# A change to a kernel

A Trainium2 kernel in raw Bass. Each change is traced through the code before it is run; then its result is given, and at the end why.

## The inputs

From the reference program:

~~~python
D_MODEL = 1024
BATCH = 1
SEQ = 256
DEPTH = 1
CHUNK = 64
Q_BLOCK = 128
RWKV_WIDTH = D_MODEL // 2
RWKV_HEAD = 64
RWKV_HEADS = RWKV_WIDTH // RWKV_HEAD
DECAY_LORA = 64
AAA_LORA = 64
GATE_LORA = 128
DIFF_WIDTH = D_MODEL - RWKV_WIDTH
DIFF_HEAD = 64
DIFF_HEADS = DIFF_WIDTH // (2 * DIFF_HEAD)
MEM_LEN = 256
XATTN_HEADS = 4
XATTN_HEAD = D_MODEL // XATTN_HEADS
N_EXPERTS = 32
TOP_K = 4
D_FF = D_MODEL
SWIGLU_LIMIT = 7.0
SWIGLU_ALPHA = 1.702
MOE_BLOCK = 256
NORM_EPS = 1e-5
GN_EPS = 64e-5
RWKV_COL_SIZES = (RWKV_WIDTH, RWKV_WIDTH, RWKV_WIDTH, DECAY_LORA, AAA_LORA, GATE_LORA)
SHIFT_COLS = sum(RWKV_COL_SIZES)
IN_COLS = SHIFT_COLS + 3 * DIFF_WIDTH
kernel_name = "hybrid_rwkv7_diffattn_moe_block"
_drawn_inputs = setup_inputs
def setup_inputs(seed: int = 0) -> dict:
    key = jax.random.key(seed)
    ks = iter(jax.random.split(key, 40))
    L, D, E, F = DEPTH, D_MODEL, N_EXPERTS, D_FF
    nrm = lambda shape, s: jax.random.normal(next(ks), shape, jnp.float32) * s
    ratio = jnp.linspace(0.0, 1.0, RWKV_WIDTH, dtype=jnp.float32)
    return {
        "x": nrm((BATCH, SEQ, D), 1.0),
        "mem": nrm((BATCH, MEM_LEN, D), 1.0),
        "norm1_g": 1.0 + nrm((L, D), 0.02),
        "w_in": nrm((L, D, IN_COLS), D ** -0.5),
        "mu_shift": jax.random.uniform(next(ks), (L, SHIFT_COLS), jnp.float32),
        "w0": (-6.5 + 5.0 * ratio ** 0.9)[None, :] + nrm((L, RWKV_WIDTH), 0.1),
        "w2": nrm((L, DECAY_LORA, RWKV_WIDTH), 0.1 * DECAY_LORA ** -0.5),
        "a0": nrm((L, RWKV_WIDTH), 0.1),
        "a2": nrm((L, AAA_LORA, RWKV_WIDTH), AAA_LORA ** -0.5),
        "g2": nrm((L, GATE_LORA, RWKV_WIDTH), GATE_LORA ** -0.5),
        "k_k": 0.85 + nrm((L, RWKV_WIDTH), 0.02),
        "k_a": 1.0 + nrm((L, RWKV_WIDTH), 0.02),
        "r_k": nrm((L, RWKV_HEADS, RWKV_HEAD), 0.1),
        "lnx_g": 1.0 + nrm((L, RWKV_WIDTH), 0.02),
        "lnx_b": nrm((L, RWKV_WIDTH), 0.02),
        "lam_q1": nrm((L, DIFF_HEAD), 0.1),
        "lam_k1": nrm((L, DIFF_HEAD), 0.1),
        "lam_q2": nrm((L, DIFF_HEAD), 0.1),
        "lam_k2": nrm((L, DIFF_HEAD), 0.1),
        "subln_g": 1.0 + nrm((L, 2 * DIFF_HEAD), 0.02),
        "w_out": nrm((L, D, D), D ** -0.5),
        "norm2_g": 1.0 + nrm((L, D), 0.02),
        "mem_norm_g": 1.0 + nrm((L, D), 0.02),
        "wq_x": nrm((L, D, D), D ** -0.5),
        "wkv_x": nrm((L, D, 2 * D), D ** -0.5),
        "wo_x": nrm((L, D, D), D ** -0.5),
        "norm3_g": 1.0 + nrm((L, D), 0.02),
        "router_w": nrm((L, D, E), D ** -0.5),
        "router_b": nrm((L, E), 0.01),
        "moe_w1": nrm((L, E, D, 2 * F), D ** -0.5),
        "moe_b1": nrm((L, E, 2 * F), 0.01),
        "moe_w2": nrm((L, E, F, D), F ** -0.5),
        "moe_b2": nrm((L, E, D), 0.01),
        "final_g": 1.0 + nrm((D,), 0.02),
    }
def setup_inputs(seed=0):
    import zlib
    import numpy as np
    out = dict(_drawn_inputs(seed))
    spreads = {}
    factors = {'w2': 4.234,
     'k_k': 4.781,
     'k_a': 2.906,
     'lnx_g': 2.67,
     'norm2_g': 5.141,
     'mem_norm_g': 4.244,
     'moe_b1': 38.543,
     'moe_b2': 44.625,
     'final_g': 8.089,
     'norm3_g': 3.971,
     'router_b': 8.0}
    for name, (base, spread) in spreads.items():
        noise = np.random.default_rng([zlib.crc32(name.encode()), seed]).standard_normal(out[name].shape)
        drawn = base * np.exp(spread * noise) if base else spread * noise
        out[name] = __import__('jax').numpy.asarray(drawn.astype(out[name].dtype))
    for name, factor in factors.items():
        out[name] = (out[name] * factor).astype(out[name].dtype)
    return out
~~~

## The kernel

This version passes the check below. Parts that the changes do not touch are left out, as marked.

~~~python
import itertools
from contextlib import ExitStack
import concourse.bass as bass
from concourse import mybir
F32 = mybir.dt.float32
BF16 = mybir.dt.bfloat16
I32 = mybir.dt.int32
U32 = mybir.dt.uint32
ALU = mybir.AluOpType
ACT = mybir.ActivationFunctionType
AX = mybir.AxisListType
P = 128
T = 256
NT = T // P
D = 1024
KC = D // P
# ... lines 17 to 23 left out
E = 32
# ... lines 25 to 32 left out
XSCALE = (D // XH) ** -0.5
DSCALE = 64 ** -0.5
NEG_EXP_HALF = -0.6065306597126334
SLOT = 2048
RING = 12
PRE = 3
UNIT = 4 * SLOT
# ... lines 40 to 44 left out
WCOL = 256
BLK = 64
PASSES = T // BLK
ROWS = [("norm1_g", KC), ("mu_shift", SHIFT // P), ("w0", 4), ("a0", 4), ("k_k", 4), ("k_a", 4), ("r_k", 4),
        ("lnx_g", 4), ("lnx_b", 4), ("norm2_g", KC), ("mem_norm_g", KC), ("norm3_g", KC), ("subln_g", 1)]
ROW = {}
NROWS = 0
for _name, _n in ROWS:
    ROW[_name] = NROWS
    NROWS += _n
PRE_CHUNKS = {}
for _w, _m, _ns in (("in", "w_in", (2, 3, 6, 0, 1, 4, 5, 7, 8, 9, 10, 11, 12)), ("kv", "wkv_x", (0, 1, 2, 3, 4, 5)),
# ... lines 57 to 63 stand in the diff
        def sb(name, shape, dt=F32):
            return ctx.enter_context(nc.sbuf_tensor(name, shape, dt))
        sems = {}
        def sem(name):
            if name not in sems:
                sems[name] = ctx.enter_context(nc.semaphore(name))
            return sems[name]
        ring = sb("ring", [P, RING, SLOT])
        NF = 25088
        arena = sb("arena", [P, NF])
        ps = ctx.enter_context(nc.psum_tensor("ps", [P, 8, 512], F32))
        def cut(at, *shape):
            n = 1
            for s in shape:
                n *= s
            assert at + n <= NF
            v = arena[:, at:at + n]
            if len(shape) == 2:
                v = v.rearrange("p (a b) -> p a b", a=shape[0])
            if len(shape) == 3:
                v = v.rearrange("p (a b c) -> p a b c", a=shape[0], b=shape[1])
            if len(shape) == 4:
                v = v.rearrange("p (a b c d) -> p a b c d", a=shape[0], b=shape[1], c=shape[2])
            return v
        def side(slot, *shape):
            v = ring[:, slot:RING, :].rearrange("p a b -> p (a b)")
# ... lines 90 to 100 left out
        H0, XT0, E0, P0, AR0, BT0, KT0, BK0, GT0, QD0 = 0, 2048, 4096, 11264, 14848, 16896, 17920, 18944, 20992, 22016
        h = cut(H0, NT, D)
        xT = cut(XT0, KC, T)
        lw, cs, aa, kk, t1, t2 = (cut(E0 + 1024 * n, NP, T) for n in range(6))
        t3 = cut(QD0 + 2048, NP, T)
        pT = cut(P0, SHIFT // P, T)
# ... lines 107 to 110 left out
        xs = cut(BK0, NT, D)
# ... lines 112 to 123 left out
        kmT = side(10, KC, T)
        memT = side(3, KC, T)
        memN = side(4, NT, D)
        vm = side(11, NT, D)
# ... lines 128 to 131 left out
        Yn = cut(P0 + 1024, NT, RW)
# ... lines 133 to 136 left out
        atT = [cut(P0 + 2048 + 512 * n, 512) for n in range(2)]
# ... lines 138 to 141 left out
        dsq = cut(P0 + 3072, 512)
        osq = side(11, P)
        squares = cut(P0, D)
        sd = cut(P0 + 3072, NP, HD)
        bv = rT
        qx = cut(E0, KC, T)
        x2T = cut(E0 + 2048, KC, T)
        oT = cut(E0 + 2048, KC, T)
        px = [cut(P0 + 1024 * n, 2, 2, T) for n in range(XH // 2)]
        pxT = [cut(AR0 + 1024 * n, NT, 2, T) for n in range(XH // 2)]
        x3T = cut(E0, KC, T)
# ... lines 153 to 158 left out
        M0 = P0
        xe, xeT, gg, sg, ll, yy = (cut(M0 + 512 * n, 512) for n in range(6))
        ac, acT = sg, gg
        sel = cut(M0 + 3072, NT, BLK)
        selg = cut(M0 + 3200, NT, P)
        GT = cut(M0 + 3456, T)
        onehot = cut(M0 + 3712, BLK)
        post = cut(M0 + 3776, NT, PASSES + 1, E)
        gate = cut(M0 + 4096, NT, E)
        mask = cut(M0 + 4160, NT, E)
        fing = cut(M0 + 4480, D)
        flat = lambda v: v.rearrange("p a b -> p (a b)")
        units = [flat(ring[:, 4 * u:4 * u + 4, :]) for u in range(3)] + [cut(XT0, UNIT), cut(BT0, UNIT)]
# ... lines 172 to 175 left out
        iota = sb("iota", [P, P])
# ... lines 177 to 181 left out
        identE = sb("identE", [P, E + 1])
        prm = sb("prm", [P, NROWS])
        rws = sb("rws", [P, KC, E])
# ... lines 185 to 189 left out
        st = sb("st", [P, 64])
# ... lines 191 to 307 left out
        def begin(pe, name):
# ... lines 309 to 311 left out
            return ps[:, b, :]
        def done(ins, name):
            ins.then_inc(filled[where[name][0]], 1)
        def product(eng, name):
            b, k = where[name]
            eng.wait_ge(filled[b], k)
            return ps[:, b, :]
        def drain(ins, name):
            ins.then_inc(drained[where[name][0]], 1)
        def taken(eng, name):
            b, k = where[name]
            eng.wait_ge(drained[b], k)
        landed = [sem(f"slot{s}_landed") for s in range(PRE)]
# ... lines 325 to 331 stand in the diff
        def rows_dma(eng, rows):
            for name, n in rows:
                src = a[name]
                src = src[0].rearrange("h n -> (h n)") if name == "r_k" else src[0]
                eng.dma_start(prow[ROW[name]:ROW[name] + n, :], src.rearrange("(r p) -> r p", p=P)).then_inc(sem("rows_in"), 16)
        block = ctx.enter_context(nc.Block())
        @block.sync
        def _(sp):
            for i in range(NT):
                sp.dma_start(h[:, i, :], a["x"][0, i * P:(i + 1) * P, :]).then_inc(sem(f"x{i}_in"), 16)
            rows_dma(sp, ROWS[7:])
            w1v, w2v = a["moe_w1"], a["moe_w2"]
            H = UNIT // 2
            def unit(n, half=None):
                e, t = n // PER, n % PER
                src, dst = (w1v[e, t] if t < 2 else w2v[e]), units[n % SLOTS]
                return (dst, src) if half is None else (dst[:, half * H:(half + 1) * H], src[:, half * H:(half + 1) * H])
            def load(n, half=None):
                sp.dma_start(*unit(n, half)).then_inc(unit_landed[n % SLOTS], 16)
            def released(n, half=1):
                e, t = n // PER, n % PER
                if t == 0:
                    sp.wait_ge(eused, 3 * e + half + 1)
                elif half == 0:
                    sp.wait_ge(eused, 3 * e + t + 1)
# ... lines 357 to 367 stand in the diff
                    sp.dma_start(lora[0:64, :], a["w2"][0]).then_inc(sem("lora_in"), 16)
                    sp.dma_start(lora[64:128, :], a["a2"][0]).then_inc(sem("lora_in"), 16)
                    sp.dma_start(g2s[:, :], a["g2"][0]).then_inc(sem("lora_in"), 16)
                    sp.dma_start(rws[:, :, :], a["router_w"][0].rearrange("(k p) e -> p k e", p=P)).then_inc(sem("router_in"), 16)
                    sp.dma_start(rbs[:, :], a["router_b"].to_broadcast([P, E])).then_inc(sem("router_in"), 16)
                    for m, name in enumerate(("lam_q1", "lam_k1", "lam_q2", "lam_k2")):
                        sp.dma_start(lamv[:, m, :], a[name].to_broadcast([P, HD])).then_inc(sem("lam_in"), 16)
                if n >= ORDER.index("out0") + PRE and early:
                    if n == ORDER.index("out0") + PRE:
                        sp.wait_ge(sem("mixers_through"), 1)
                        sp.wait_ge(sem("yT_ready"), NT)
                    load(early.pop(0))
            assert not early
            sp.wait_ge(sem("yy_ready"), 1)
            for c in range(2):
                sp.dma_start(yy[c * BLK:c * BLK + E, :], a["moe_b2"][0][:, c * 512:(c + 1) * 512]).then_inc(sem("b2_in"), 16)
            sp.wait_ge(sem("cross_through"), 1)
            load(2)
            product(sp, "kv7")
            product(sp, "wo2")
            product(sp, "wo3")
            load(0)
            for g in range(4):
                sp.dma_start(b1a[g * E:(g + 1) * E, :], a["moe_b1"][0][:, g * 512:(g + 1) * 512]).then_inc(sem("b1_in"), 16)
            sp.dma_start(fing[:, :], a["final_g"].unsqueeze(0).to_broadcast([P, D])).then_inc(sem("fing_in"), 16)
            product(sp, "logit1")
            load(3)
            def load_last():
                for n in range(UNITS_ALL - PER, UNITS_ALL):
                    yield n
                    load(n, 0)
                    sp.dma_start(*unit(n, 1)).then_inc(sem(f"last{n % PER}_rest_landed"), 16)
            for n in range(SLOTS, UNITS_ALL - PER):
                if n in SPLIT:
# ... lines 402 to 404 left out
                    sp.dma_start(*unit(n, 1)).then_inc(sem(f"unit{n}_rest_landed"), 16)
# ... lines 406 to 410 left out
            sp.wait_ge(sem("npass_ready"), 1)
            np_ = sp.value_load(npass[0:1, 0:1], min_val=1, max_val=PASSES)
            with sp.If(np_ > 1):
                with sp.Fori(1, np_) as q:
                    sp.wait_ge(sem("yy_filled"), q * E)
                    def released_again(n):
                        e, t = n // PER, n % PER
                        if t == 0:
                            sp.wait_ge(eused, q * (3 * E) + (3 * e + 2))
                        else:
                            sp.wait_ge(sem("hid_filled" if t == 1 else "yy_filled"), q * E + (e + 1))
                    for n in range(UNITS_ALL - PER):
                        if n >= SLOTS:
                            released_again(n - SLOTS)
# ... lines 425 to 436 stand in the diff
            n = [0]
            def link(ins):
                n[0] += 1
                ins.then_inc(sem("pool_step"), 1)
                pool.wait_ge(sem("pool_step"), n[0])
            link(g.memset(ident[:, :], 0.0))
            link(g.affine_select(out=ident[:, :], in_=ident[:, :], compare_op=ALU.not_equal, fill=1.0, base=0,
                                 pattern=[[-1, P]], channel_multiplier=1))
            pool.sem_inc(sem("ident_ready"), 1)
# ... lines 446 to 470 left out
            link(g.iota(iota[:, :].rearrange("p (a b) -> p a b", a=2), [[0, 2], [1, BLK]], base=0, channel_multiplier=0,
                        allow_small_or_imprecise_dtypes=True))
            link(g.iota(iotaE[:, :], [[1, E]], base=0, channel_multiplier=0, allow_small_or_imprecise_dtypes=True))
# ... lines 474 to 481 left out
            link(g.memset(identE[:, :], 0.0))
            for q in range(4):
                link(g.affine_select(out=identE[:, 0:E], in_=identE[:, 0:E], compare_op=ALU.not_equal, fill=1.0, base=-q * E,
                                     pattern=[[-1, E]], channel_multiplier=1))
                link(g.affine_select(out=identE[:, E:E + 1], in_=identE[:, E:E + 1], compare_op=ALU.not_equal, fill=1.0, base=-q * E,
# ... lines 487 to 494 left out
        def _(act):
# ... lines 496 to 502 left out
            def sumsq(src, col):
                for i in range(NT):
                    link(s.activation(squares[:, :], src[:, i, :], ACT.Square, accum_out=st[:, col + i:col + i + 1]))
                act.sem_inc(sem("stat_ready"), 1)
            act.wait_ge(sem("ones_ready"), 1)
            link(s.activation(st[:, 63:64], ones[:, 0:1], ACT.Square))
            for i in range(NT):
                act.wait_ge(sem(f"x{i}_in"), 16)
                link(s.activation(squares[:, :], h[:, i, :], ACT.Square, accum_out=st[:, 2 + i:3 + i]))
# ... lines 512 to 571 left out
            for m in range(2):
                copy(vd[:, :, m * WCOL:(m + 1) * WCOL], f"in{11 + m}", two)
# ... lines 574 to 586 left out
            def exps(u):
# ... lines 588 to 592 left out
                for c in range(2):
                    src = ps[:, where[f"sc{u}{c}"][0], :]
                    for m, hh in enumerate(heads):
# ... lines 596 to 603 left out
            def head_outputs(u):
# ... lines 605 to 608 left out
                for hh in heads:
                    link(s.activation(osq[:, :], odn[:, i, hh * P:(hh + 1) * P], ACT.Square,
                                      accum_out=st[:, 8 + 4 * i + hh:9 + 4 * i + hh]))
# ... lines 612 to 633 left out
            for i in range(NT):
                for hh in range(DH):
                    link(s.activation(odn[:, i, hh * P:(hh + 1) * P], odn[:, i, hh * P:(hh + 1) * P], ACT.Copy,
                                      scale=st[:, 8 + 4 * i + hh:9 + 4 * i + hh]))
# ... lines 638 to 641 left out
            for i in range(NT):
                o = product(act, f"odT{i}")
                drain(s.activation(xT[:, NP:KC, i * P:(i + 1) * P], four(o), ACT.Copy, scale=lam[:, 5:6]), f"odT{i}")
            act.wait_ge(sem("centred_ready"), 1)
            for hh in range(NH):
                link(s.activation(osq[:, 0:HD], Yn[:, 0, hh * HD:(hh + 1) * HD], ACT.Square, accum_out=st[:, 16 + hh:17 + hh]))
            act.sem_inc(sem("ysq_ready"), 1)
            copy(kmT[:, 6:8, :], "kv3", two)
            for m in range(2):
                copy(vm[:, :, m * WCOL:(m + 1) * WCOL], f"kv{4 + m}", two)
# ... lines 652 to 660 left out
            copy(vm[:, :, 2 * WCOL:3 * WCOL], "kv6", two)
            for m in range(4):
                copy(qx[:, 2 * m:2 * m + 2, :], f"wq{m}", two)
            for m in range(XH // 2):
                for i in range(NT):
                    act.wait_ge(sem("xmax_ready"), 2 * m + i + 1)
                    src = two(ps[:, where[f"xs{m}{i}"][0], :])
                    for q in range(2):
                        col = 4 * m + 2 * i + q
                        ins = s.activation(px[m][:, i, q, :], src[:, q, :], ACT.Exp, scale=st[:, 36 + i:37 + i], bias=xst[:, col:col + 1],
# ... lines 671 to 674 left out
            copy(vm[:, :, 3 * WCOL:4 * WCOL], "kv7", two)
# ... lines 676 to 684 left out
            act.wait_ge(sem("sums_opened"), 4)
            for b in range(4):
                s.activation(ps[:, b, :], h[:, b // 2, b % 2 * 512:(b % 2 + 1) * 512], ACT.Copy).then_inc(sem("sums_begun"), 1)
            product(act, "gateT")
            s.activation(GT[:, :], ps[:, where["gateT"][0], 0:T], ACT.Copy).then_inc(sem("GT_ready"), 1)
            act.wait_ge(sem("xe_filled"), 1)
            s.activation(xe[:, :], ps[:, 6, :], ACT.Copy).then_inc(sem("xe_ready"), 1)
            act.wait_ge(sem("npass_ready"), 1)
            np_ = act.value_load(npass[0:1, 0:1], min_val=1, max_val=PASSES)
# ... lines 694 to 702 stand in the diff
                act.wait_ge(sem("acT_filled"), it + 1)
                s.activation(acT[:, :], ps[:, 7, :], ACT.Copy).then_inc(sem("acT_ready"), 1)
            with act.Fori(0, np_) as q:
# ... lines 706 to 717 stand in the diff
                    act.wait_ge(sem("scaled_by_gain"), 2)
                s.activation(cut(P0 + i * D, D), ps[:, 2 * i:2 * i + 2, :].rearrange("p a b -> p (a b)"), ACT.Square,
                             accum_out=st[:, 32 + i:33 + i]).then_inc(sem("out_stat_ready"), 1)
            act.wait_ge(sem("out_rstd_ready"), 2)
# ... lines 722 to 727 stand in the diff
            def weights(label):
                n = ORDER.index(label)
                pe.wait_ge(landed[n % PRE], 16 * (n // PRE + 1))
                return ring[:, n % PRE, :].rearrange("p (k n) -> p k n", k=KC)
            def turned_parts(label, src):
                w = weights(label)
                o = begin(pe, label)
                for q in range(2):
                    for k in range(KC):
                        ins = t.matmul(o[:, q * T:(q + 1) * T], w[:, k, q * P:(q + 1) * P], src[:, k, :],
                                       start=(k == 0), stop=(k == KC - 1))
                        if k == KC // 2 - 1:
# ... lines 740 to 747 left out
            def natural(label, src, before=lambda i: None):
                w = weights(label)
                o = begin(pe, label)
                for i in range(NT):
                    before(i)
                    for k in range(KC):
                        ins = t.matmul(o[:, i * WCOL:(i + 1) * WCOL], src[:, k, i * P:(i + 1) * P], w[:, k, :],
                                       start=(k == 0), stop=(k == KC - 1))
                done(ins, label)
            def turn4(name, srcs):
                o = begin(pe, name)
                for q, v in enumerate(srcs):
# ... lines 760 to 845 left out
            def scores(u):
# ... lines 847 to 849 left out
                for m, hh in enumerate(heads):
# ... lines 851 to 858 left out
            def values(u):
                i, heads = UNITS[u]
                oo = begin(pe, f"od{u}")
                taken(pe, f"at{u}")
                for m, hh in enumerate(heads):
                    for kb in range(i + 1):
                        ins = t.matmul(oo[:, m * P:(m + 1) * P], atT[u % 2][:, (m * (i + 1) + kb) * P:(m * (i + 1) + kb + 1) * P],
                                       vd[:, kb, hh * P:(hh + 1) * P], start=(kb == 0), stop=(kb == i))
                done(ins, f"od{u}")
# ... lines 868 to 1026 left out
            def router(q):
                for i in range(NT):
                    taken(pe, f"h2T{2 * i + q}")
                for i in range(NT):
                    for k in range(4 * q, 4 * q + 4):
                        ins = t.matmul(logits[i][:, 0:E], x3T[:, k, i * P:(i + 1) * P], rws[:, k, :], start=(k == 0),
                                       stop=(k == KC - 1))
# ... lines 1034 to 1041 left out
            for b in range(4):
                t.matmul(ps[:, b, :], ident[:, :].bitcast(BF16)[:, 0:P], masks[:, :, :].rearrange("p a b -> p (a b)").bitcast(BF16)[:, 0:512],
# ... lines 1044 to 1051 left out
            def gather():
                for i in range(NT):
                    for c in range(2):
                        ins = t.matmul(ps[c * BLK:(c + 1) * BLK, 6, :], sel[:, i, :], h[:, i, c * 512:(c + 1) * 512],
                                       start=(i == 0), stop=(i == NT - 1), skip_group_check=True)
                ins.then_inc(sem("xe_filled"), 1)
            def gather_turn():
                for m in range(4):
                    ins = t.transpose(ps[:, 6, m * P:(m + 1) * P], xe[:, m * P:(m + 1) * P], ident[:, :])
                ins.then_inc(sem("xeT_filled"), 1)
            def gate_turn():
                for i in range(NT):
                    ins = t.transpose(ps[:, 7, i * P:(i + 1) * P], selg[:, i, :], ident[:, :])
                ins.then_inc(sem("GT_filled"), 1)
            def scatter():
                for i in range(NT):
                    for c in range(2):
                        rows = slice(c * BLK, (c + 1) * BLK)
                        ins = t.matmul(ps[:, 2 * i + c, :], GT[rows, i * P:(i + 1) * P], yy[rows, :], start=False, stop=False,
# ... lines 1071 to 1074 left out
            pe.wait_ge(sem("sel_ready"), 2)
            gather()
            pe.wait_ge(sem("gates_ready"), 1)
            o = begin(pe, "gateT")
            for i in range(NT):
                ins = t.transpose(o[:, i * P:(i + 1) * P], selg[:, i, :], ident[:, :])
# ... lines 1081 to 1084 left out
            np_ = pe.value_load(npass[0:1, 0:1], min_val=1, max_val=PASSES)
            taken(pe, "h2T2")
            pe.wait_ge(sem("GT_ready"), 1)
# ... lines 1088 to 1090 left out
            def expert(it, j, landings, q_, last=False):
                def arrived(t):
                    n = PER * j + t
                    pe.wait_ge(unit_landed[n % SLOTS], landings[n % SLOTS] * 16 + (n // SLOTS * 16 + 16))
                    if n in SPLIT:
                        pe.wait_ge(sem(f"unit{n}_rest_landed"), 16)
                    return units[n % SLOTS]
                def rest_arrived(t):
                    if last:
                        pe.wait_ge(sem(f"last{t}_rest_landed"), q_ * 16 + 16)
                def move():
                    pe.wait_ge(sem("GT_ready"), it + 1)
                    pe.wait_ge(sem("yy_ready"), it + 1)
# ... lines 1104 to 1111 stand in the diff
                pe.wait_ge(sem("onehot_ready"), it + 1)
                pe.wait_ge(sem("lin_read"), it + 1)
                for b in range(2):
                    for c in range(2):
                        g = slice((2 * b + c) * E, (2 * b + c + 1) * E)
                        t.matmul(ps[c * BLK:(c + 1) * BLK, 4 + b, :], onehot[g, :], b1a[g, :], start=True, stop=False,
                                 tile_position=((2 * b + c) * E, c * BLK), skip_group_check=True)
                pe.wait_ge(sem("xeT_ready"), it + 1)
                for u in range(2):
                    w = arrived(u)
                    for k in range(4 * u, 4 * u + 4):
                        for b in range(2):
                            for c in range(2):
                                f0 = (k % 4) * SLOT + b * F + c * 512
                                col = (k % 4) * P + (k // 4) * BLK
                                ins = t.matmul(ps[c * BLK:(c + 1) * BLK, 4 + b, :], xeT[:, col:col + BLK], w[:, f0:f0 + 512],
                                               start=False, stop=(k == KC - 1), skip_group_check=True)
                        if k in (1, 3):
# ... lines 1130 to 1148 stand in the diff
                for k in range(KC):
                    col = (k % 4) * P + (k // 4) * BLK
                    for c in range(2):
                        f0 = k * D + c * 512
                        ins = t.matmul(ps[c * BLK:(c + 1) * BLK, 7, :], acT[:, col:col + BLK], w[:, f0:f0 + 512],
                                       start=(k == 0), stop=(k == KC - 1), skip_group_check=True)
                    if k == 3:
# ... lines 1156 to 1161 stand in the diff
            with pe.Fori(0, np_) as q_:
                with pe.Fori(0, E // TURN) as r:
                    landings = landings_before(q_, r * PER)
                    first = pe.snap(q_ * E + r * TURN)
                    for j in range(TURN):
                        expert(pe.snap(first + j) if j else first, j, landings, q_)
                landings = landings_before(q_, E // TURN * PER)
                for j in range(E % TURN):
                    expert(pe.snap(q_ * E + (E // TURN * TURN + j)), j, landings, q_, j == E % TURN - 1)
            n_it = pe.snap(np_ * E)
            pe.wait_ge(sem("GT_ready"), n_it + 1)
            pe.wait_ge(sem("yy_ready"), n_it + 1)
            for i in range(NT):
                for c in range(2):
                    rows = slice(c * BLK, (c + 1) * BLK)
                    t.matmul(ps[:, 2 * i + c, :], GT[rows, i * P:(i + 1) * P], yy[rows, :], start=False, stop=True,
                             skip_group_check=True).then_inc(sem("sum_ready"), 1)
        @block.vector
        def _(dve):
# ... lines 1181 to 1191 left out
            def rsqrt(y, x, s1, s2):
                link(v.tensor_scalar(s1, x, -0.5, None, ALU.mult))
                link(v.tensor_scalar(y.bitcast(I32), x.bitcast(I32), -0.5, 1597463007.0, ALU.mult, ALU.add))
                for _ in range(3):
                    link(v.tensor_tensor(s2, y, y, ALU.mult))
                    link(v.tensor_tensor(s2, s2, s1, ALU.mult))
                    link(v.scalar_tensor_tensor(out=y, in0=s2, scalar=1.5, in1=y, op0=ALU.add, op1=ALU.mult))
            def rstd(c0, c1, width, eps):
                x = st[:, c0:c1]
                link(v.tensor_scalar(x, x, 1.0 / width, eps, ALU.mult, ALU.add))
                rsqrt(x, x, wk[:, 0:c1 - c0], wk[:, 32:32 + c1 - c0])
# ... lines 1203 to 1208 left out
            for i in range(NT):
                dve.wait_ge(sem("x_stat_ready"), i + 1)
                rstd(2 + i, 3 + i, D, EPS)
                v.tensor_scalar(xs[:, i, :], h[:, i, :], st[:, 2 + i:3 + i], None, ALU.mult).then_inc(sem("x_scaled"), 1)
# ... lines 1213 to 1217 left out
            link(v.tensor_scalar(mu1[:, :], prm[:, ROW["mu_shift"]:ROW["mu_shift"] + 14], -1.0, 1.0, ALU.mult, ALU.add))
# ... lines 1219 to 1221 left out
            rstd(0, 2, D, EPS)
            for i in range(NT):
                v.tensor_scalar(memN[:, i, :], memN[:, i, :], st[:, i:i + 1], None, ALU.mult).then_inc(sem("mem_scaled"), 1)
            dve.wait_ge(sem("const_ready"), 1)
            shifts = [0]
            def shift(m):
# ... lines 1228 to 1230 left out
                for q in range(2):
                    j = 2 * m + q
                    mu = prm[:, ROW["mu_shift"] + j:ROW["mu_shift"] + j + 1]
                    ins = v.scalar_tensor_tensor(out=pT[:, j, 1:T], in0=src[:, q, 0:T - 1], scalar=mu, in1=pT[:, j, 1:T],
                                                 op0=ALU.mult, op1=ALU.add)
# ... lines 1236 to 1250 left out
            link(v.tensor_scalar(pT[:, 13, :], pT[:, 13, :], 0.5, 0.5, ALU.mult, ALU.add))
# ... lines 1252 to 1265 left out
            link(v.tensor_scalar(lw[:, :, :], lw[:, :, :], 1.0, 0.5 * NEG_EXP_HALF, ALU.add, ALU.mult))
            for j in range(NP):
                ins = v.tensor_tensor_scan(cs[:, j, :], keep[:, :], lw[:, j, :], 0.0, ALU.mult, ALU.add)
# ... lines 1269 to 1277 left out
            link(v.tensor_scalar(aa[:, :, :], aa[:, :, :], 0.5, 0.5, ALU.mult, ALU.add))
# ... lines 1279 to 1289 left out
            for j in range(NP):
                ins = v.tensor_tensor(t34[:, j], tail[:, j, :].unsqueeze(2).to_broadcast([P, NCH, CH]), cs4[:, j], ALU.subtract)
            link(ins)
            dve.sem_inc(sem("rest_ready"), 1)
            for j in range(NP):
                link(v.tensor_scalar(KT[:, j, :], aa[:, j, :], 1.0, pr("k_a", j), ALU.subtract, ALU.mult))
                link(v.scalar_tensor_tensor(out=kT[:, j, :], in0=KT[:, j, :], scalar=1.0, in1=kT[:, j, :], op0=ALU.add, op1=ALU.mult))
# ... lines 1297 to 1367 left out
            for q in range(4):
                i, h0 = q // 2, 4 * (q % 2)
                o = four(product(dve, f"z3{q}"))
                drain(v.tensor_tensor(Zf[:, i, h0:h0 + 4, :], o, Z1[:, i, h0:h0 + 4, :], ALU.add), f"z3{q}")
            for i in range(NT):
                o = four(product(dve, f"Rh{i}"))
                drain(v.tensor_tensor(RhT[:, :, i * P:(i + 1) * P], o, AR[:, :, i, 1, :], ALU.add), f"Rh{i}")
# ... lines 1375 to 1399 left out
            for c in range(1, NCH - 1):
                taken(dve, f"PP{c}")
                link(v.tensor_tensor(sd[:, :, :], St[:, c, :, :], dec[:, :, c:c + 1].to_broadcast([P, NP, HD]), ALU.mult))
                link(v.tensor_tensor(sd[:, :, :], sd[:, :, :], PhiPsi[:, c, :, HD:P], ALU.add))
                for q in range(2):
                    rows = slice(q * HD, (q + 1) * HD)
                    o = product(dve, f"S{c}{q}")[rows, 0:NP * HD].rearrange("p (j k) -> p j k", j=NP)
                    dlink(v.tensor_tensor(St[rows, c + 1, :, :], o, sd[rows, :, :], ALU.add), f"S{c}{q}")
# ... lines 1408 to 1419 left out
            link(v.reduce_sum(st[:, 24:32], dsq[:, :].rearrange("p (h k) -> p h k", h=NH), AX.X))
            dve.wait_ge(sem("ysq_ready"), 1)
            rstd(16, 32, HD, GN_EPS)
            for i in range(NT):
                yv = Yn[:, i, :].rearrange("p (h k) -> p h k", h=NH)
                link(v.tensor_tensor(yv, yv, st[:, 16 + 8 * i:24 + 8 * i].unsqueeze(2).to_broadcast([P, NH, HD]), ALU.mult))
                dve.sem_inc(sem("yn_ready"), 1)
            o = four(product(dve, "ynT0"))
            for j in range(NP):
                ins = v.tensor_scalar(xT[:, j, 0:P], o[:, j, :], pr("lnx_g", j), pr("lnx_b", j), ALU.mult, ALU.add)
# ... lines 1430 to 1432 left out
            for i in range(NT):
                tok = slice(i * P, (i + 1) * P)
                taken(dve, f"ynT{i}")
                link(v.tensor_tensor(xT[:, 0:NP, tok], xT[:, 0:NP, tok], bv[:, :, tok], ALU.add))
# ... lines 1437 to 1443 left out
            def residual(w, s, dst, g):
                for m in range(4):
                    o = two(product(dve, f"{w}{m}"))
                    hv = h[:, :, m * WCOL:(m + 1) * WCOL]
                    dlink(v.tensor_tensor(hv, o, hv, ALU.add), f"{w}{m}")
# ... lines 1449 to 1453 left out
            v.memset(yy[:, :], 0.0).then_inc(sem("yy_ready"), 1)
            link(v.memset(selg[:, :, :], 0.0))
            residual("out", "h1", x2T, "norm2_g")
            dve.wait_ge(sem("stat_ready"), 2)
            rstd(4, 6, D, EPS)
            link(v.tensor_scalar(st[:, 36:38], st[:, 4:6], XSCALE, None, ALU.mult))
            link(v.tensor_scalar(st[:, 38:40], st[:, 4:6], -XSCALE, None, ALU.mult))
            for m in range(XH // 2):
                for i in range(NT):
# ... lines 1463 to 1465 left out
                    link(v.tensor_scalar(xst[:, col:col + 2], xst[:, col:col + 2], st[:, 38 + i:39 + i], None, ALU.mult))
                    dve.sem_inc(sem("xmax_ready"), 1)
            for m in range(XH // 2):
                for i in range(NT):
# ... lines 1470 to 1472 left out
                    link(v.tensor_tensor(px[m][:, i, :, :], px[m][:, i, :, :], xst[:, col:col + 2].unsqueeze(2).to_broadcast([P, 2, T]), ALU.mult))
# ... lines 1474 to 1485 left out
            rstd(6, 8, D, EPS)
            dve.sem_inc(sem("lin_read"), 1)
            v.tensor_copy(onehot[:, :], identE[:, 0:1].to_broadcast([P, BLK])).then_inc(sem("onehot_ready"), 1)
            dve.wait_ge(sem("router_in"), 32)
            for i in range(NT):
                drain(v.scalar_tensor_tensor(out=lg[:, i, :], in0=product(dve, f"logit{i}")[:, 0:E], scalar=st[:, 6 + i:7 + i],
                                             in1=rbs[:, :], op0=ALU.mult, op1=ALU.add), f"logit{i}")
# ... lines 1493 to 1503 left out
            for i in range(NT):
                ins = v.tensor_tensor(picks[:, i, :, :], iotaE[:, :].unsqueeze(1).to_broadcast([P, TOPK, E]),
                                      rt[:, 32 + 8 * i:36 + 8 * i].unsqueeze(2).to_broadcast([P, TOPK, E]), ALU.is_equal)
# ... lines 1507 to 1512 left out
            link(v.tensor_tensor(ex, ex, rt[:, 20:22].unsqueeze(2).to_broadcast([P, NT, TOPK]), ALU.mult))
            for i in range(NT):
                ins = v.tensor_tensor(picks[:, i, :, :], picks[:, i, :, :],
                                      rt[:, 24 + 4 * i:28 + 4 * i].unsqueeze(2).to_broadcast([P, TOPK, E]), ALU.mult)
            link(ins)
            link(v.reduce_sum(gate[:, :, :], picks[:, :, :, :].rearrange("p i k e -> p i e k"), AX.X))
            v.tensor_copy(selg[:, :, :].rearrange("p i (q c) -> p i q c", q=2)[:, :, :, 0:E],
                          gate[:, :, :].unsqueeze(2).to_broadcast([P, NT, 2, E])).then_inc(sem("gates_ready"), 1)
            o = product(dve, "pos")
            link(v.scalar_tensor_tensor(out=queue[:, :, :], in0=o[:, 0:NT * E].rearrange("p (i e) -> p i e", i=NT), scalar=1.0,
                                        in1=mask[:, :, :], op0=ALU.add, op1=ALU.mult))
            link(v.tensor_scalar(post[:, :, 0, :], queue[:, :, :], -1.0, None, ALU.add))
            postv = [post[:, i, :, :].rearrange("p k e -> p (k e)") for i in range(NT)]
            for i in range(NT):
                v.tensor_scalar(sel[:, i, :], iota[:, 0:BLK], postv[i][:, 0:1], st[:, 6 + i:7 + i], ALU.is_equal, ALU.mult).then_inc(sem("sel_ready"), 1)
            link(v.reduce_max(rt[0:1, 48:49], o[0:1, 2 * E:3 * E], AX.X))
            link(v.tensor_scalar(rt[0:1, 49:50], rt[0:1, 48:49], float(BLK), 1.0, ALU.is_gt, ALU.add))
            for k in range(2, PASSES):
                link(v.tensor_scalar(rt[0:1, 50:51], rt[0:1, 48:49], float(k * BLK), None, ALU.is_gt))
                link(v.tensor_tensor(rt[0:1, 49:50], rt[0:1, 49:50], rt[0:1, 50:51], ALU.add))
            dlink(v.tensor_copy(npass[0:1, 0:1], rt[0:1, 49:50]), "pos")
            dve.sem_inc(sem("npass_ready"), 1)
            for k in range(1, PASSES + 1):
                ins = v.tensor_scalar(post[:, :, k, :], queue[:, :, :], -1.0 - BLK * k, None, ALU.add)
            link(ins)
            r = ROW["norm3_g"]
            gains = prm[:, r:r + KC].rearrange("p (c m) -> p m c", c=2).unsqueeze(3).to_broadcast([P, 4, 2, BLK])
            def take_block():
                v.tensor_tensor(xeT[:, :].rearrange("p (m c t) -> p m c t", m=4, c=2),
                                ps[:, 6, :].rearrange("p (m c t) -> p m c t", m=4, c=2), gains, ALU.mult).then_inc(sem("xeT_ready"), 1)
# ... lines 1543 to 1574 stand in the diff
                dve.wait_ge(sem("sum_ready"), 3 + c)
                v.tensor_tensor(h[:, 1, cols], ps[:, 2 + c, :], fing[:, cols], ALU.mult).then_inc(sem("scaled_by_gain"), 1)
            def out_rstd(i):
                dve.wait_ge(sem("out_stat_ready"), i + 1)
                x, y, s2 = st[:, 34 + i:35 + i], st[:, 36 + i:37 + i], st[:, 38 + i:39 + i]
                link(v.tensor_scalar(x, st[:, 32 + i:33 + i], -0.5 / D, -0.5 * EPS, ALU.mult, ALU.add))
                link(v.tensor_scalar(y.bitcast(I32), x.bitcast(I32), -0.5, 519526879.0, ALU.mult, ALU.add))
                for _ in range(3):
                    link(v.scalar_tensor_tensor(out=s2, in0=y, scalar=y, in1=x, op0=ALU.mult, op1=ALU.mult))
                    link(v.scalar_tensor_tensor(out=y, in0=s2, scalar=1.5, in1=y, op0=ALU.add, op1=ALU.mult))
# ... lines 1585 to 1588 left out
            for c in range(2):
                cols = slice(c * 512, (c + 1) * 512)
                v.scalar_tensor_tensor(out=h[:, 0, cols], in0=ps[:, c, :], scalar=y, in1=fing[:, cols], op0=ALU.mult,
                                       op1=ALU.mult).then_inc(sem("y0_ready"), 1)
_INS = ["x", "mem", "norm1_g", "w_in", "mu_shift", "w0", "w2", "a0", "a2", "g2", "k_k", "k_a", "r_k", "lnx_g", "lnx_b",
        "lam_q1", "lam_k1", "lam_q2", "lam_k2", "subln_g", "w_out", "norm2_g", "mem_norm_g", "wq_x", "wkv_x", "wo_x",
        "norm3_g", "router_w", "router_b", "moe_w1", "moe_b1", "moe_w2", "moe_b2", "final_g"]
def kernel(**inputs):
    import numpy as _np
    import concourse.bacc as _bacc
    from concourse import mybir as _mybir
# ... lines 1600 to 1606 stand in the diff
    for name in _INS:
        v = _np.asarray(inputs[name])
        v = _np.ascontiguousarray(packed[name](v) if name in packed else v)
        arrays[f"in_{name}"] = v
        aps[name] = nc.dram_tensor(f"in_{name}", v.shape, _mybir.dt.from_np(v.dtype), kind="ExternalInput").ap()
    out = nc.dram_tensor("out_0", (1, T, D), F32, kind="ExternalOutput").ap()
    program(nc, aps, out)
    r = _run(nc, [arrays], core_ids=[0])
    return r.results[0]["out_0"]
~~~

## The check

Each version is built for the chip and then run in the instruction-level simulator with its race detector on. The run must end, and the outputs must be finite and agree with the reference within bounds. A version can fail by a data race, a semaphore race, a deadlock, NaN or inf, wrong values, a read of memory that it has not written, or a refusal by the build. The simulator fills memory that was never written with NaN and refuses most reads of bytes that still belong to an earlier tile. The race detector takes semaphore waits and drains, with what follows from them, as order. Queue order serves between TensorE's matmuls and transposes, except in the row-tile case below; on another engine it does not order a compute instruction's write after an earlier compute instruction's read, whatever the distance. It also counts as data races, when nothing orders them, two engines on one PSUM bank and 32-partition quadrant, reads included; two matmuls from different row tiles of one tiling mode into one bank and quadrant; and two Pool instructions in which different Q7 cores both read or both write the same 16 partitions, the cores being counted from each operand's start partition. A wait on an engine's compute instruction covers its earlier compute instructions. Most reads of SBUF or PSUM bytes last written under another tensor's name are refused, padding included.

## Change 1, to the kernel above

~~~diff
--- before.py
+++ after.py
@@ -57,7 +57,7 @@
                     ("out", "w_out", range(4)), ("kv", "wkv_x", (6,)), ("wq", "wq_x", range(4)), ("kv", "wkv_x", (7,)),
                     ("wo", "wo_x", range(4))):
     for _n in _ns:
-        PRE_CHUNKS[f"{_w}{_n}"] = (_m, _n * WCOL)
+        PRE_CHUNKS[f"{_w}{_n}"] = (_m, _n)
 ORDER = list(PRE_CHUNKS)
 def program(nc, a, out):
     with ExitStack() as ctx:
@@ -325,7 +325,6 @@
         unit_landed = [sem(f"unit{u}_landed") for u in range(SLOTS)]
         uses = [len(range(u, UNITS_ALL, SLOTS)) for u in range(SLOTS)]
         eused = sem("expert_units_used")
-        mats = {n: a[n][0] for n in ("wkv_x", "w_in", "w_out", "wq_x", "wo_x")}
         def gbc(name, n0, n):
             r = ROW[name] + n0
             return prm[:, r:r + n].unsqueeze(2).to_broadcast([P, n, P])
@@ -357,11 +356,10 @@
                 else:
                     sp.wait_ge(sem("hid_filled" if t == 1 else "yy_filled"), e + 1)
             early = [1, 4]
-            for n, (w, c0) in enumerate(PRE_CHUNKS.values()):
+            for n, (w, part) in enumerate(PRE_CHUNKS.values()):
                 if n >= PRE:
                     product(sp, ORDER[n - PRE])
-                sp.dma_start(ring[:, n % PRE, :].rearrange("p (k n) -> p k n", k=KC),
-                             mats[w][:, c0:c0 + WCOL].rearrange("(k p) n -> p k n", p=P)).then_inc(landed[n % PRE], 16)
+                sp.dma_start(ring[:, n % PRE, :], a[w][part]).then_inc(landed[n % PRE], 16)
                 if n == 1:
                     sp.dma_start(memN[:, :, :], a["mem"][0].rearrange("(i p) d -> p i d", p=P)).then_inc(sem("mem_in"), 16)
                 if n == 2:
@@ -425,12 +423,11 @@
                         load(n)
                     for n in load_last():
                         released_again(n - SLOTS)
-            for i in range(NT):
-                for c in range(2):
-                    sp.wait_ge(sem(f"y{i}_ready"), c + 1)
-                    sp.dma_start(out[0, i * P:(i + 1) * P, c * 512:(c + 1) * 512], h[:, i, c * 512:(c + 1) * 512])\
-                      .then_inc(sem("out_written"), 16)
-            sp.wait_ge(sem("out_written"), 64)
+            for c in range(2):
+                sp.wait_ge(sem("y0_ready"), c + 1)
+                sp.dma_start(out[0, 0:P, c * 512:(c + 1) * 512], h[:, 0, c * 512:(c + 1) * 512]).then_inc(sem("out_written"), 16)
+            sp.wait_ge(sem("out_written"), 32)
+            sp.wait_ge(sem("out1_written"), 16)
         @block.gpsimd
         def _(pool):
             g = nc.gpsimd
@@ -694,9 +691,10 @@
             def sigmoid(it):
                 act.wait_ge(sem("gate_ready"), it + 1)
                 s.activation(sg[:, :], gg[:, :], ACT.Sigmoid, scale=1.702).then_inc(sem("sig_ready"), 1)
-            def take_gathered(it):
+            def take_gates(it):
                 act.wait_ge(sem("GT_filled"), it + 1)
                 s.activation(GT[:, :], ps[:, 7, 0:T], ACT.Copy).then_inc(sem("GT_ready"), 1)
+            def take_gathered(it):
                 act.wait_ge(sem("xe_filled"), it + 2)
                 s.activation(xe[:, :], ps[:, 6, :], ACT.Copy).then_inc(sem("xe_ready"), 1)
             def take_turned(it):
@@ -706,12 +704,14 @@
                 with act.Fori(0, E - 1) as e:
                     it = act.snap(q * E + e)
                     sigmoid(it)
+                    take_gates(it)
                     take_gathered(it)
                     take_turned(it)
                 it = act.snap(q * E + (E - 1))
+                sigmoid(it)
+                take_gates(it)
+                take_turned(it)
                 take_gathered(it)
-                sigmoid(it)
-                take_turned(it)
             for i in range(NT):
                 act.wait_ge(sem("sum_ready"), 2 * i + 2)
                 if i == 1:
@@ -722,6 +722,8 @@
             for c in range(2):
                 hv = h[:, 1, c * 512:(c + 1) * 512]
                 s.activation(hv, hv, ACT.Copy, scale=st[:, 37:38]).then_inc(sem("y1_ready"), 1)
+            act.wait_ge(sem("y1_ready"), 2)
+            act.dma_start(out[0, P:2 * P, :], h[:, 1, :]).then_inc(sem("out1_written"), 16)
         @block.tensor
         def _(pe):
             t = nc.tensor
@@ -1104,8 +1106,6 @@
                     scatter()
                     pe.wait_ge(sem("selg_ready"), it * 2 + 2)
                     gate_turn()
-                    pe.wait_ge(sem("sel_ready"), it * 2 + 4)
-                    gather()
                 def turn_gathered():
                     pe.wait_ge(sem("xe_ready"), it + 2)
                     gather_turn()
@@ -1130,19 +1130,20 @@
                             ins.then_inc(eused, 1)
                         if k in (1, 5):
                             rest_arrived(u)
-                    if last and u == 0:
-                        move()
                 ins.then_inc(sem("hid_filled"), 1)
-                if last:
-                    turn_gathered()
-                else:
-                    move()
+                move()
+                if not last:
+                    pe.wait_ge(sem("sel_ready"), it * 2 + 4)
+                    gather()
                 pe.wait_ge(sem("GT_ready"), it + 2)
                 pe.wait_ge(sem("ac_ready"), it + 1)
                 for m in range(4):
                     ins = t.transpose(ps[:, 7, m * P:(m + 1) * P], ac[:, m * P:(m + 1) * P], ident[:, :])
                 ins.then_inc(sem("acT_filled"), 1)
-                if not last:
+                if last:
+                    pe.wait_ge(sem("sel_ready"), it * 2 + 4)
+                    gather()
+                else:
                     turn_gathered()
                 pe.wait_ge(sem("acT_ready"), it + 1)
                 w = arrived(2)
@@ -1156,6 +1157,8 @@
                         ins.then_inc(eused, 1)
                         rest_arrived(2)
                 ins.then_inc(sem("yy_filled"), 1)
+                if last:
+                    turn_gathered()
             def landings_before(q_, turns):
                 a, b = (pe.snap(q_ * uses[s] + turns) for s in (0, 1))
                 return [a] + [b] * (SLOTS - 1)
@@ -1543,32 +1546,38 @@
             dve.wait_ge(sem("xeT_filled"), 1)
             take_block()
             np_ = dve.value_load(npass[0:1, 0:1], min_val=1, max_val=PASSES)
-            with dve.Fori(0, np_) as q_:
-                with dve.Fori(0, E) as e:
-                    it = dve.snap(q_ * E + e)
-                    dve.wait_ge(sem("GT_ready"), it + 1)
-                    for i in range(NT):
-                        v.tensor_scalar(selg[:, i, :], iota[:, :], postv[i][:, bass.ds(it, 1)], gate[:, i, bass.ds(e, 1)],
-                                        ALU.is_equal, ALU.mult).then_inc(sem("selg_ready"), 1)
-                    dve.wait_ge(sem("xe_filled"), it + 1)
-                    for i in range(NT):
-                        v.tensor_scalar(sel[:, i, :], iota[:, 0:BLK], postv[i][:, bass.ds(it + 1, 1)], st[:, 6 + i:7 + i], ALU.is_equal, ALU.mult)\
-                            .then_inc(sem("sel_ready"), 1)
-                    dve.wait_ge(sem("hid_filled"), it + 1)
-                    v.tensor_scalar(gg[:, :], ps[:, 4, :], 7.0, None, ALU.min).then_inc(sem("gate_ready"), 1)
-                    v.tensor_scalar(ll[:, :], ps[:, 5, :], 7.0, -7.0, ALU.min, ALU.max).then_inc(sem("lin_read"), 1)
-                    v.tensor_copy(onehot[:, :], identE[:, bass.ds(e + 1, 1)].to_broadcast([P, BLK])).then_inc(sem("onehot_ready"), 1)
-                    dve.wait_ge(sem("lin_read"), it + 2)
-                    dve.wait_ge(sem("gate_ready"), it + 1)
-                    v.scalar_tensor_tensor(out=ll[:, :], in0=ll[:, :], scalar=1.0, in1=gg[:, :], op0=ALU.add, op1=ALU.mult)\
-                        .then_inc(sem("swi_step"), 1)
-                    dve.wait_ge(sem("swi_step"), it + 1)
-                    dve.wait_ge(sem("sig_ready"), it + 1)
-                    v.tensor_tensor(ac[:, :], ll[:, :], sg[:, :], ALU.mult).then_inc(sem("ac_ready"), 1)
+            def expert(it, e, last=False):
+                dve.wait_ge(sem("GT_ready"), it + 1)
+                for i in range(NT):
+                    v.tensor_scalar(selg[:, i, :], iota[:, :], postv[i][:, bass.ds(it, 1)], gate[:, i, bass.ds(e, 1)],
+                                    ALU.is_equal, ALU.mult).then_inc(sem("selg_ready"), 1)
+                dve.wait_ge(sem("xe_filled"), it + 1)
+                for i in range(NT):
+                    v.tensor_scalar(sel[:, i, :], iota[:, 0:BLK], postv[i][:, bass.ds(it + 1, 1)], st[:, 6 + i:7 + i], ALU.is_equal, ALU.mult)\
+                        .then_inc(sem("sel_ready"), 1)
+                dve.wait_ge(sem("hid_filled"), it + 1)
+                v.tensor_scalar(gg[:, :], ps[:, 4, :], 7.0, None, ALU.min).then_inc(sem("gate_ready"), 1)
+                v.tensor_scalar(ll[:, :], ps[:, 5, :], 7.0, -7.0, ALU.min, ALU.max).then_inc(sem("lin_read"), 1)
+                v.tensor_copy(onehot[:, :], identE[:, bass.ds(e + 1, 1)].to_broadcast([P, BLK])).then_inc(sem("onehot_ready"), 1)
+                dve.wait_ge(sem("lin_read"), it + 2)
+                dve.wait_ge(sem("gate_ready"), it + 1)
+                v.scalar_tensor_tensor(out=ll[:, :], in0=ll[:, :], scalar=1.0, in1=gg[:, :], op0=ALU.add, op1=ALU.mult)\
+                    .then_inc(sem("swi_step"), 1)
+                dve.wait_ge(sem("swi_step"), it + 1)
+                dve.wait_ge(sem("sig_ready"), it + 1)
+                v.tensor_tensor(ac[:, :], ll[:, :], sg[:, :], ALU.mult).then_inc(sem("ac_ready"), 1)
+                if not last:
                     dve.wait_ge(sem("xeT_filled"), it + 2)
                     take_block()
-                    dve.wait_ge(sem("yy_filled"), it + 1)
-                    v.tensor_copy(yy[:, :], ps[:, 7, :]).then_inc(sem("yy_ready"), 1)
+                dve.wait_ge(sem("yy_filled"), it + 1)
+                v.tensor_copy(yy[:, :], ps[:, 7, :]).then_inc(sem("yy_ready"), 1)
+                if last:
+                    dve.wait_ge(sem("xeT_filled"), it + 2)
+                    take_block()
+            with dve.Fori(0, np_) as q_:
+                with dve.Fori(0, E - 1) as e:
+                    expert(dve.snap(q_ * E + e), e)
+                expert(dve.snap(q_ * E + (E - 1)), E - 1, True)
             dve.wait_ge(sem("fing_in"), 16)
             for c in range(2):
                 cols = slice(c * 512, (c + 1) * 512)
@@ -1600,7 +1609,9 @@
     from concourse.bass_utils import run_bass_kernel_spmd as _run
     nc = _bacc.Bacc("TRN2", target_bir_lowering=False, num_devices=1)
     arrays, aps = {}, {}
-    packed = {
+    def in_chunks(v):
+        return v[0].reshape(KC, P, -1, WCOL).transpose(2, 1, 0, 3).reshape(-1, P, SLOT)
+    packed = {name: in_chunks for name in ("wkv_x", "w_in", "w_out", "wq_x", "wo_x")} | {
         "moe_w1": lambda v: v[0].reshape(E, 2, 4, P, 2 * F).transpose(0, 1, 3, 2, 4).reshape(E, 2, P, UNIT),
         "moe_w2": lambda v: v[0].reshape(E, KC, P, D).transpose(0, 2, 1, 3).reshape(E, P, UNIT),
     }
~~~

### Trace

1. The diff, hunk by hunk.
- `PRE_CHUNKS` holds a part number, not a column.
- `mats` is removed.
- The ring load becomes `ring[:, n % PRE, :]` from `a[w][part]`.
- Output: SP writes row block 0 and waits `out_written` 32 and `out1_written` 16.
- ACT: `take_gates` is split from `take_gathered`; the last expert runs sigmoid, gates, turned, gathered.
- ACT tail: waits `y1_ready` 2, then one DMA of `h[:, 1, :]`.
- PE: `gather()` leaves `move()`; `move()` always follows `hid_filled`; in the last expert the gather follows the acT transposes and `turn_gathered()` follows `yy_filled`.
- DVE: `expert(it, e, last)`; for the last expert `take_block()` comes after the yy copy.
- Host: `in_chunks` packs five matrices.

2. Does packing keep the layout? `v[0]` of w_in is 1024 x 3328, reshaped to (8, 128, 13, 256), transposed to (13, 128, 8, 256), then (13, 128, 2048). Row p, column k*256+n of part c is source row k*128+p, column c*256+n. The old load put `(k p) n -> p k n` in the slot, the same bytes. wkv_x gives 8 parts, the square matrices 4; the largest indices 12, 7 and 3 fit. Each load still has one +16 on `landed[n % PRE]`. Other uses of `mats`, if any, would be in omitted lines.

3. Are the output DMAs complete and ordered? SP issues two into `out_written`, total 32. ACT writes both halves of `h[:, 1]`, each raising `y1_ready`, and waits 2 before its DMA; SP waits that DMA's 16. A DMA from ACT is a legal HWDGE DMA by the Trainium skill's page "DMA: Bandwidth & Descriptors". Both row blocks are covered.

4. A normal expert, it = 0. PE: hid, `hid_filled` 1, GT_ready 1, yy_ready 1, scatter, selg_ready 2, gate turn into bank 7, sel_ready 4, gather into bank 6, GT_ready 2, ac_ready 1, acT transposes, xe_ready 2, gather turn, acT_ready 1, bank 7 matmuls, `yy_filled` 1. ACT: sigmoid, GT, xe, acT. DVE: selg, sel, gg, ll, ac, xeT, yy. All waits match, with the former order. At it = 30 the same counts shift by 30.

5. Can the last expert, it = 31, deadlock? PE needs yy_ready 32, selg_ready 64, then GT_ready 33 from `take_gates(31)`, which waits GT_filled 32. It needs ac_ready 32; DVE makes ac before any wait on yy_filled or xeT_filled. acT_filled 32 goes out, then sel_ready 66, already given after xe_filled 32. Gather raises xe_filled to 33. ACT does acT first, then xe. PE waits acT_ready 32, runs bank 7, raises yy_filled to 32, then waits xe_ready 33 and turns. DVE copies yy, waits xeT_filled 33 and takes the block. No cycle.

6. Does a second pass fit? At it = 32, PE waits xeT_ready 33, lin_read 33, onehot_ready 33. `take_block` for the last expert raised the first; DVE waits xe_filled 33 and GT_ready 33, both present. `bass.ds(e + 1, 1)` at e = 31 is column 32 of a 33-column identE. `last` on PE is j = 1 of E % TURN = 2, when TURN equals the five ring units: expert 31, matching DVE and ACT.

7. Bank reuse in the last expert. Bank 6 gather comes after PE waited xeT_ready 32, so the earlier DVE read is done. ACT reads bank 6 after xe_filled 33, and the turn waits xe_ready 33. Bank 7: gate turn follows yy_ready 32, acT transposes follow GT_ready 33, matmuls follow acT_ready 32, and DVE reads after yy_filled 32. Each engine handover in banks 6 and 7 has its wait.

8. SBUF reuse inside the loop. `sel` is rewritten after the preceding gather. xe is rewritten after xe_filled, later on PE than the previous turn. xeT is rewritten after xeT_filled 33, later than the hid matmuls. `acT` is gg, read by DVE before ac_ready. GT is rewritten after the scatter. These hold.

9. What covers the moved `take_block` write after the loop? It writes xeT, `cut(M0 + 512, 512)` with M0 = P0, i.e. P0+512 to P0+1023. After the loop ACT runs, for i = 0, `s.activation(cut(P0 + i * D, D), ...)`, writing P0 to P0+1023, which includes all of xeT. Its only wait is `sum_ready` 2; `scaled_by_gain` is waited only under `if i == 1`.

10. Does sum_ready 2 carry the take_block? With np_ = 1, n_it = 32, PE waits `GT_ready` 33 and `yy_ready` 33, then its scatter matmuls raise sum_ready. yy_ready 33 comes from `v.tensor_copy(yy...)`, now in front of `take_block()`. A wait on it covers DVE work up to that copy, not the later xeT write. Formerly take_block stood before the copy and was covered. GT_ready 33 comes from ACT well before. No wait on xeT_ready 33 exists in PE's tail.

11. Could another chain close it? The gather turn precedes the final scatter on PE, so sum_ready proves that bank 6 was filled, which only enables DVE's take_block and does not show it finished. ACT and DVE then both write P0+512 to P0+1023 on all partitions. ACT's earlier waits concern expert 31 work before that block. With more passes only the final pass has this gap: between passes PE waits xeT_ready. Two engines' writes to the same SBUF bytes are therefore unordered.

12. Nothing earlier is found failing; packing, DMAs and loop counts close. The xeT bytes are dead by then, so values would probably survive. The forecast is a data race between DVE's last `take_block` write of xeT and ACT's first Square write over the same columns, missing on every schedule.

Verdict before the run: it fails with a data race (chance of passing: 5 in 100).

### Result

The version failed with a data race.

~~~text
RaceCondition: Single-core race (core 0)
WRITE(arena) without proper synchronization with prior op WRITE(arena) which is DVE instruction #756, but this WRITE is only synchronized with DVE instructions through #755.
Prior Instruction I-4639 : DVE TensorTensor wait:S[xeT_filled]>=R[DVE_tmp_4628] out=[dt.float32@arena_set+11776:[[25088, 128], [1, 512]]] in=[dt.float32@ps_set+3072:[[4096, 128], [1, 512]], dt.float32@prm_set+66:[[75, 128], [1, 4], [4, 2], [0, 64]]] op=AluOpType.mult  update:S[xeT_ready]++1
Current Instruction I-1232 : ACT Activation wait:S[sum_ready]>=2 out=[dt.float32@arena_set+11264:[[25088, 128], [1, 1024]], dt.float32@st_set+32:[[64, 128], [1, 1]]] in=[dt.float32@ps_set:[[4096, 128], [1, 1024]], 0, 1, 0] func=ActivationFunctionType.Square  update:S[out_stat_ready]++1
~~~

## Trying a fix

Steps 9 to 11 found it: I-4639 is the last `take_block`, writing xeT at arena 11776; I-1232 is ACT's first Square, writing 1024 columns from 11264 under `sum_ready` 2 only. ACT must wait for the last `xeT_ready`; a PE wait would also hold the scatter.

~~~diff
--- before.py
+++ after.py
@@ -713,4 +713,5 @@
                 take_turned(it)
                 take_gathered(it)
+            act.wait_ge(sem("xeT_ready"), np_ * E + 1)
             for i in range(NT):
                 act.wait_ge(sem("sum_ready"), 2 * i + 2)
~~~

One `take_block` before the loop and E per pass give np_ * E + 1 increments, all from DVE, so the wait names the final write. That block needs only PE's last gather turn, whose ACT inputs precede the wait, so no cycle arises. The remaining risks are the register expression after ACT's loop and another race that the first one hid; the second Square stays behind `scaled_by_gain`. Chance of passing: 90 in 100.

The patched version passed the check.

The run confirms that the wait orders the two writes; it shows nothing of a second pass unless one ran, and the patched version was not run on a chip. The patch cures the fault, giving up any overlap of ACT's first Square with the last `take_block()`. "ACT must wait" is too strong: an `xeT_ready` wait in PE's tail would serve. "needs only PE's last gather turn" omits the yy copy queued before it.

## Why change 1 failed

By the check's text, a wait on an engine's compute instruction covers its earlier compute instructions, never a later one. Before the change `take_block()` stood ahead of the yy copy, so PE's tail wait on `yy_ready` covered it. By the printed code no read of `xeT` or of the squares follows the final pass; only `accum_out` is used. Either write order leaves the output unchanged, so only the checker objects.

The trace in hindsight. The forecast was right; steps 9 to 11 decided it. Step 6 is false in "when TURN equals the five ring units": `units` holds three slices of the ring and two cuts of the arena. The remainder 2 for 32 experts holds for a turn of 5, but `TURN` stands in left-out lines, so the step holds only under the condition that it states.

Step 4 is false in "At it = 30 the same counts shift by 30": `selg_ready` and `sel_ready` are waited for at `it * 2 + 2` and `it * 2 + 4`, so those two shift by 60; step 5 uses the right values, 64 and 66.

Step 2 left other uses of `mats` to omitted lines; the build got past that, which settles it. Steps 5 and 7 on deadlock and bank reuse are borne out by the patched version, which keeps the same expert loop.

To carry over. When a write is moved behind the instruction whose semaphore other engines wait on, list every later user of those bytes, under any name that aliases them, and check that its waits still reach the moved write, especially after the loop's last trip.
